# A change to a kernel

A Trainium2 kernel in raw Bass. Each change is traced through the code before it is run; then its result is given, and at the end why.

## The inputs

From the reference program:

~~~python
D_MODEL = 1024
BATCH = 1
SEQ = 512
DEPTH = 1
DEC_BATCH = 8
DEC_SEQ = 8
PAST_LEN = 256
PAGE_SIZE = 128
D_A = 512
CONV_W = 31
N_HEADS = 8
N_KV = 2
GROUP = N_HEADS // N_KV
HEAD_DIM = 64
D_ATT = N_HEADS * HEAD_DIM
N_IDX_HEADS = 4
D_IDX = 64
TOPK_MAX = 256
N_BUCKETS = 32
MAX_DIST = 128
Q_BLOCK = 128
D_C = 512
N_CGROUPS = 8
CHUNK = 128
N_EXPERTS = 16
N_GROUPS = 4
EXPERTS_PER_GROUP = N_EXPERTS // N_GROUPS
TOP_K_EXPERTS = 2
D_EXPERT = 512
ALPHA = (2 * DEPTH) ** 0.25
BETA = (8 * DEPTH) ** -0.25
LN_EPS = 1e-5
SPLIT_SIZES = [2 * D_A, D_ATT, N_KV * HEAD_DIM, N_KV * HEAD_DIM, N_IDX_HEADS * D_IDX, D_IDX, N_IDX_HEADS, 2 * D_C, 3 * D_MODEL]
SPLIT_OFFSETS = [int(o) for o in np.cumsum(SPLIT_SIZES)[:-1]]
D_IN = int(sum(SPLIT_SIZES))
kernel_name = "hybrid_conv_dsa_gmlp_moe_step"
~~~

The reference program's inputs, by name, type and shape:

~~~text
x_prompt: float32 [1, 512, 1024]
x_sample: float32 [8, 8, 1024]
cache_k: float32 [1, 20, 128, 2, 64]
cache_v: float32 [1, 20, 128, 2, 64]
cache_kidx: float32 [1, 20, 128, 64]
state_conv: float32 [1, 8, 30, 512]
page_table: int32 [8, 2]
c_prompt: float32 [1, 1024]
c_sample: float32 [8, 1024]
w_ada: float32 [1, 1024, 6144]
b_ada: float32 [1, 6144]
w_in: float32 [1, 1024, 6212]
b_in: float32 [1, 6212]
conv_k: float32 [1, 31, 512]
conv_b: float32 [1, 512]
lnA_g: float32 [1, 512]
lnA_b: float32 [1, 512]
lnC_g: float32 [1, 512]
lnC_b: float32 [1, 512]
w_s: float32 [1, 8, 128, 128]
b_s: float32 [1, 8, 128]
w_pa: float32 [1, 512, 1024]
w_pb: float32 [1, 512, 1024]
w_pc: float32 [1, 512, 1024]
w_o: float32 [1, 1024, 1024]
ln1_g: float32 [1, 1024]
ln1_b: float32 [1, 1024]
ln2_g: float32 [1, 1024]
ln2_b: float32 [1, 1024]
rel_table: float32 [32, 8]
w_router: float32 [1024, 16]
router_bias: float32 [16]
w_e_gate: float32 [1, 16, 1024, 512]
w_e_up: float32 [1, 16, 1024, 512]
w_e_down: float32 [1, 16, 512, 1024]
~~~

## The kernel

This version passes the check below. Parts that the changes do not touch are left out, as marked.

~~~python
import math
from contextlib import ExitStack
import numpy as np
import concourse.bass as bass
from concourse import mybir
F32 = mybir.dt.float32
I32 = mybir.dt.int32
ALU = mybir.AluOpType
ACT = mybir.ActivationFunctionType
AX = mybir.AxisListType
P = 128
D = 1024
KT = D // P
SEQ, NB, ST = 512, 8, 8
NS = NB * ST
NTOK = SEQ + NS
NT = 5
# ... lines 18 to 20 left out
DA, CW = 512, 31
# ... lines 22 to 25 left out
NE, NG, DE = 16, 4, 512
TOPK_P, TOPK_S = 128, 66
ALPHA = 2.0 ** 0.25
EPS = 1e-5
SLEN = 640
TABLE_END = 511
NEG, REPL, SELD = -1e30, -3e38, -2e38
# ... lines 33 to 38 stand in the diff
FIRST = [sum(NB_AT[:i]) for i in range(NE + 1)]
NBLK = FIRST[NE]
MIN_CAP = BLK * min(BLOCKS_OF)
MORE = -(-(NTOK - MIN_CAP) // TS)
TILES = -(-NBLK * BLK // TS)
NOV = 10
NHI = TILES + NOV
FAR_ROWS = TILES * TS
SLOTS = NHI * TS
FAR = 65536.0
C_A, C_AG, C_Q, C_K, C_V, C_QI, C_KI, C_WI, C_U, C_VV, C_G = 0, 512, 1024, 1536, 1664, 1792, 2048, 2112, 2116, 2628, 3140
# ... lines 50 to 56 stand in the diff
SLOT = 4096
GATED_AT = SLOT + SLOT // 2
A_CON = 0
A_RING = K_N
A_MG = A_RING + 3 * SLOT
A_HT = A_MG + 8 * NTOK
# ... lines 63 to 84 left out
A_SM = A_GT + 4 * HALF + 70
# ... lines 86 to 103 left out
A_QM = A_KTS + NB * PAST
A_VP = A_QM + 2 * (NB * P + P)
# ... lines 106 to 112 stand in the diff
A_H2 = A_R + 2 * D
A_H2T = A_H2 + 2 * D
A_RO = A_H2T + D
assert A_VP + 16 * P <= A_QK and A_HOT + 4 * P + 60 <= A_AE and A_RO + 1119 + R_ALL <= A_SM and SLEN <= NT * 512
A_G = A_BC
A_HG = A_G + 2 * D
A_DOWN3 = A_XR
A_HE = A_XR
A_HET = A_HE + 2 * DE
# ... lines 122 to 134 stand in the diff
        plan += [("acc", 2 * g, 0, 6), ("adp", g + 1), ("acc", 2 * g + 1, 0, 3), ("mT", g + 1), ("mod", g + 1), ("acc", 2 * g + 1, 3, 6)]
    plan += [("acc", 6, 0, 6)]
# ... lines 137 to 243 left out
class Steps:
    def __init__(self, eng, sem):
        self.eng, self.sem, self.n = eng, sem, 0
    def done(self, ins):
        ins.then_inc(self.sem, 1)
        self.n += 1
        return self.n
    def need(self, n=None):
        self.eng.wait_ge(self.sem, self.n if n is None else n)
    def link(self, ins):
        self.done(ins)
        self.need()
def build(nc, I, O, con_d, oh_d):
    tab_d = nc.dram_tensor("tables", [8, P, SLEN], F32).ap()
# ... lines 258 to 269 stand in the diff
        v = arena[:, at:at + n]
        if len(dims) == 2:
            v = v.rearrange("p (a b) -> p a b", b=dims[1])
        elif len(dims) == 3:
            v = v.rearrange("p (a b c) -> p a b c", b=dims[1], c=dims[2])
        elif len(dims) == 4:
            v = v.rearrange("p (a b c d) -> p a b c d", b=dims[1], c=dims[2], d=dims[3])
        return v
    con = V(A_CON, K_N)
    ident = con[:, K_ID:K_ID + P]
# ... lines 280 to 290 left out
    UN, VN = V(A_UN, NT, 512), V(A_VN, NT, 512)
    QT, KTT, QIT, KIT = V(A_QK, NC, NTOK), V(A_QK + 4 * NTOK, NTOK), V(A_QK + 5 * NTOK, 2, NTOK), V(A_QK + 7 * NTOK, NTOK)
    WS, BD, VA = V(A_WS, NCG, P), V(A_BD, NCG, NB, ST), V(A_VA, NT, P)
    PAR, PARH = V(A_PAR, NR), V(A_PAR + NR, NR)
# ... lines 295 to 297 left out
    BM, LP, PTT = V(A_BM, 2, 512), V(A_LP, 2, 512), V(A_PT, 2, 512)
    GT, PJ = V(A_GT, 2, HALF), V(A_GT + 2 * HALF, 2, HALF)
    sm = lambda o, n: arena[:, A_SM + o:A_SM + o + n]
    WI, MX8, STAT, MV, RSTD, NEGM, RSUM, RINV = sm(0, 20), sm(20, 8), sm(28, 12), sm(40, 2), sm(42, 1), sm(43, 2), sm(45, 2), sm(47, 2)
    VEPS, HALFN, BS2 = sm(49, 1), sm(50, 1), sm(51, 8)
# ... lines 303 to 318 left out
    X1, XR, R, H2, H2T = V(A_X1, NT, D), V(A_XR, 2, D), V(A_R, 2, D), V(A_H2, 2, D), V(A_H2T, KT, P)
# ... lines 320 to 322 left out
    SBUF_, SRES = V(r0 + 570, NT, 22), V(r0 + 680, NT, 22)
    RB, SUM5, SA, SB_, WGA, WGB = V(r0 + 790, 16), V(r0 + 806, 5), V(r0 + 811, 5), V(r0 + 816, 5), V(r0 + 821, 5), V(r0 + 826, 5)
# ... lines 325 to 349 stand in the diff
             "par": "T", "ck": "T", "ws": "T", "st": "T", "cT": "T", "mT": "T", "xT": "T", "xTs": "T", "kv": "T", "cvp": "T",
             "cvs": "T", "lnA1": "T", "lnA2": "T", "yc": "T", "pt": "T", "kit": "T", "kts": "T", "h2T": "T",
             "bd": "A", "oh": "A", "mix": "A", "dots": "A", "lg": "A", "pv": "A", "rt": "A", "cum": "A", "near": "A", "cnt": "A", "tk": None}
    ring_name = lambda key: "A" if key in EARLY[3:] else kinds[key[0]]
# ... lines 354 to 361 left out
    mm = Banks(banks[0:3], keys_of("M"), sem("mm_full"), [sem(f"mm_free{b}") for b in range(3)])
    tt = Banks(banks[3:5], keys_of("T"), sem("t_full"), [sem(f"t_free{b}") for b in range(2)])
    at = Banks(banks[5:8], keys_of("A"), sem("at_full"), [sem(f"at_free{b}") for b in range(3)])
# ... lines 365 to 375 left out
    whole_ring = arena[:, A_RING:A_RING + 3 * SLOT]
    wslot = lambda k: whole_ring[:, ring_at[k][0]:ring_at[k][0] + SLOT]
    def quarter_tiles(bank):
        return bank.rearrange("p (k n) -> p k n", n=P)
# ... lines 380 to 386 stand in the diff
    def each_further(eng, nov, one):
        with eng.If(nov > 0):
            with eng.Fori(0, NOV // 2) as i:
                for p in range(2):
                    with eng.If(nov > 2 * i + p):
                        one(2 * i + p, i, p)
    named = {}
    def ev(name):
        if name not in named:
            named[name] = sem(name)
        return named[name]
# ... lines 398 to 403 left out
    rows_of = lambda t: P if t < 4 else NS
# ... lines 405 to 505 left out
    def _(sp):
# ... lines 507 to 514 left out
        sp.dma_start(ints[0:1, I_PG:I_PG + 16], I["page_table"].rearrange("b g -> (b g)").unsqueeze(0)).then_inc(ev("page_ids"), 16)
# ... lines 516 to 522 left out
        def load_rows():
# ... lines 524 to 535 left out
            sp.dma_start(BC["lg"], I["ln1_g"].partition_broadcast(P)).then_inc(ev("rows_in"), 16)
            sp.dma_start(BC["lb"], I["ln1_b"].partition_broadcast(P)).then_inc(ev("rows_in"), 16)
        for _, what, n in sp_order:
            if what == "ring":
                if n < 2:
# ... lines 541 to 546 stand in the diff
                    sp.dma_start(W1[:, :, 128:132], w_in_cols(C_WI, C_WI + 4)).then_inc(ev("w132_in"), 16)
                load_weights(sp, n)
            elif what == "pages":
# ... lines 550 to 553 left out
                with sp.Fori(4 * n, 4 * n + 4) as g:
                    page = sp.value_load(ints[0:1, bass.ds(g, 1)], min_val=0, max_val=NPOOL - 1)
                    sp.dma_start(arena[:, bass.ds(g * P + A_KP, P)].rearrange("p (z d) -> p z d", z=2),
                                 I["cache_kidx"][0, bass.ds(page, 1)].rearrange("a s d -> (a s) d").unsqueeze(1).broadcast_to([P, 2, HD])).then_inc(ev("pages_in"), 16)
                    sp.dma_start(arena[:, bass.ds(g * P + A_VP, P)],
                                 I["cache_v"][0, bass.ds(page, 1)].rearrange("a s n d -> (a s) (n d)")).then_inc(ev("pages_in"), 16)
            elif what == "rows":
                load_rows()
            else:
                if n == 0:
                    sp.wait_ge(*tt.full(("kit", 3)))
                with sp.Fori(4 * n, 4 * n + 4) as g:
                    page = sp.value_load(ints[0:1, bass.ds(g, 1)], min_val=0, max_val=NPOOL - 1)
                    sp.dma_start(arena[:, bass.ds(g * P + A_KP, P)],
                                 I["cache_k"][0, bass.ds(page, 1)].rearrange("a s n d -> (a s) (n d)")).then_inc(ev("kpages_in"), 16)
        sp.wait_ge(ev("merged"), 48)
        sp.dma_start(WRT, I["w_router"].rearrange("(k p) e -> p k e", p=P)).then_inc(ev("router_in"), 16)
        sp.dma_start(RCON, con_d[:, K_N:K_ALL]).then_inc(ev("router_in"), 16)
        sp.dma_start(RB, I["router_bias"][0:1, :].partition_broadcast(P)).then_inc(ev("router_in"), 16)
# ... lines 573 to 584 left out
        sp.wait_ge(slot_out, rel[("wo", 1)])
        expert_weights(sp, 1, 3)
# ... lines 587 to 592 stand in the diff
            e = sp.value_load(ints[0:1, I_ORD + TURNS[i]:I_ORD + TURNS[i] + 1], min_val=0, max_val=NE - 1)
            z = 3 * (i % 2)
            sp.wait_ge(ev("hid_full"), FIRST[i - 1])
            if i == 9:
                sp.dma_start(BC2[:, 0, :], mod_d[0:1, 5 * D:6 * D].partition_broadcast(P)).then_inc(ev("rows2_in"), 16)
                sp.dma_start(BC2[0:NS, 1, :], bass.AP(mod_d.tensor, 6 * D + 5 * D, [[6 * D, NB], [0, ST], [1, D]])).then_inc(ev("rows2_in"), 16)
                sp.dma_start(BC2[:, 2, :], I["ln2_g"].partition_broadcast(P)).then_inc(ev("rows2_in"), 16)
                sp.dma_start(BC2[:, 3, :], I["ln2_b"].partition_broadcast(P)).then_inc(ev("rows2_in"), 16)
            expert_weights(sp, e, z)
            expert_weights(sp, e, z + 1)
            if i >= 3:
                sp.wait_ge(ev("dn_full"), FIRST[i - 2])
            else:
                sp.wait_ge(ev("weights_up"), 1)
            expert_down(sp, e, i % 3)
        sp.wait_ge(ev("further_known"), 1)
        nov = sp.value_load(ints[0:1, I_NOV:I_NOV + 1], min_val=0, max_val=NOV)
        def further_weights(s, i, p):
            e = sp.value_load(ints[0:1, bass.ds(s + I_E, 1)], min_val=0, max_val=NE - 1)
            sp.wait_ge(ev("hid_full"), s + (NBLK - 1))
            expert_weights(sp, e, 3 * p)
            expert_weights(sp, e, 3 * p + 1)
# ... lines 615 to 626 stand in the diff
        sp.wait_ge(ev("state_out"), 16)
        sp.wait_ge(ev("newv_out"), 16 * NT)
        sp.wait_ge(ev("vchunk_out"), 16)
    @block.gpsimd
    def _(pool):
        own = Steps(pool, ev("pool_own"))
        own.done(pool.memset(AE[:, :, 0:30], 0.0))
        own.done(pool.memset(HALFN, -0.5))
        def load_bada(n):
            if n >= 6:
                pool.wait_ge(ev("mod_row"), n - 5)
            pool.dma_start(bada_buf(n), I["b_ada"][:, 512 * n:512 * n + 512].partition_broadcast(9)).then_inc(ev(bada_in(n)[0]), 16)
# ... lines 639 to 641 left out
        def rstd(n, t=None):
            rstds[0] += 1
            pool.wait_ge(ev("var_ready"), rstds[0])
            pool.tensor_tensor(RSTD[0:n] if t is None else RSTDT[0:n, t:t + 1], VEPS[0:n], HALFN[0:n], ALU.pow).then_inc(ev("rstd_ready"), 1)
        for key in plan:
# ... lines 647 to 658 stand in the diff
                    for a, b, c in ((0, C_U, 1024), (1024, C_V, 128), (1152, C_WI, 4)):
                        pool.dma_start(BB[:, a:a + c], b_in[:, b:b + c].partition_broadcast(P)).then_inc(ev("biasb"), 16)
                    pool.dma_start(BB[:, 1156:1668], I["lnC_g"].partition_broadcast(P)).then_inc(ev("biasb"), 16)
                    pool.dma_start(BB[:, 1668:2180], I["lnC_b"].partition_broadcast(P)).then_inc(ev("biasb"), 16)
# ... lines 663 to 669 left out
            elif kind == "nat":
# ... lines 671 to 674 left out
                if what == "w":
# ... lines 676 to 678 left out
                    if t < 4:
                        dst = O["new_v_prompt"][0, 0, t * P:t * P + P].rearrange("s n d -> s (n d)")
                    else:
                        dst = O["new_v_sample"][0].rearrange("b s n d -> (b s) (n d)")
                    pool.dma_start(dst, VA[0:rows_of(t), t, :]).then_inc(ev("newv_out"), 16)
# ... lines 684 to 686 left out
                else:
# ... lines 688 to 691 left out
                    if t == 4:
                        pool.wait_ge(ev("v_full"), NT)
                        pool.dma_start(O["new_vchunk_sample"][0].rearrange("b t c -> (b t) c"), VN[0:NS, 4, :]).then_inc(ev("vchunk_out"), 16)
            elif kind == "lnA1":
                rstd(rows_of(key[1]))
            elif kind == "proj":
                _, x, f, h = key
                n = pair_no[(x, f, h)]
# ... lines 700 to 707 stand in the diff
                else:
                    own.link(pool.tensor_tensor(PJ[:, z, :], GT[:, z, :], PJ[:, z, :], ALU.mult))
# ... lines 710 to 726 left out
                    pool.wait_ge(ev("rows_in"), 16 * 9)
                rstd(n, t)
# ... lines 729 to 740 stand in the diff
            with pool.If(nov > s):
# ... lines 742 to 775 stand in the diff
        b_in = I["b_in"][0]
# ... lines 777 to 780 left out
        for n in range(NKV):
            act.dma_start(PRN[R_Q:R_Q + 4, n * HD:n * HD + HD],
                          b_in[C_Q + n * 256:C_Q + n * 256 + 256].rearrange("(c d) -> c d", d=HD)).then_inc(ev("small_in"), 16)
            act.dma_start(PRN[R_KI:R_KI + 1, n * HD:n * HD + HD], b_in[C_KI:C_KI + HD].unsqueeze(0)).then_inc(ev("small_in"), 16)
# ... lines 785 to 787 left out
        act.dma_start(PRN[NR:NR + 16, :], I["b_ada"][0, 0:2 * D].rearrange("(r n) -> r n", n=P)).then_inc(ev("small_in"), 16)
        act.dma_start(CKN[0:CW, :], I["conv_k"][0]).then_inc(ev("convk_in"), 16)
        def exps(u):
            i, c = units[u]
            if i != "s":
                k = P * (i + 1)
                for n in range(NKV):
                    act.wait_ge(ev("logits_up"), 2 * u + n + 1)
                    act.activation(LP[:, n, 0:k], LP[:, n, 0:k], ACT.Exp, bias=NEGM[:, n:n + 1], accum_out=RSUM[:, n:n + 1]).then_inc(ev("exp_done"), 1)
            else:
                act.wait_ge(ev("logits_up"), 32 + u - 15)
                act.activation(LP[:, 0, 0:320], LP[:, 0, 0:320], ACT.Exp, bias=NEGM[:, 0:1], accum_out=RSUM[:, 0:1]).then_inc(ev("exp_done"), 1)
        for key in plan:
# ... lines 801 to 845 left out
            elif kind == "fm" and key[1] != "a":
# ... lines 847 to 858 left out
                else:
                    dst, r = {"q": (QT[:, j], R_Q + j), "k": (KTT, R_K), "ki": (KIT, R_KI), "qi": (QIT[:, j % 2], R_QI + j)}[name]
# ... lines 861 to 878 left out
            elif kind in ("cvp", "cvs"):
                n, dst = (CW - 1, PTT[0:CW - 1, 0, :]) if kind == "cvp" else (NS, PTT[0:NS, 1, :])
# ... lines 881 to 890 left out
            elif kind == "nat":
# ... lines 892 to 898 left out
                else:
                    dst = UN if what == "u" else VN
# ... lines 901 to 906 left out
            elif kind == "lnA2":
# ... lines 908 to 910 left out
                for j in range(NJ):
                    if j == NJ - 1:
                        own.need()
                    last = act.activation(YT["A"][:, j, t * P:t * P + n], tt.tile(key)[:, j * P:j * P + n], ACT.Silu,
                                          bias=PAR[:, R_LB + j:R_LB + j + 1], scale=PAR[:, R_LG + j:R_LG + j + 1])
# ... lines 916 to 934 left out
            elif kind == "h2T":
# ... lines 936 to 941 left out
                act.activation(H2T[:, 4 * h:4 * h + 4, 0:n], src[:, :, 0:n], ACT.Copy).then_inc(tt.free(key), 1)
                if h == 1:
                    act.wait_ge(ev("r_known"), t + 1)
                    act.activation(X1[0:n, t, :], R[0:n, t % 2, :], ACT.Identity, bias=NMRT[0:n, t:t + 1], scale=RSTDT[0:n, t:t + 1]).then_inc(ev("x1_up"), 1)
            elif kind == "rt":
# ... lines 947 to 949 left out
                act.activation(TH[0:n, t, :], at.tile(key)[0:n, 0:NE], ACT.Tanh, scale=0.5).then_inc(at.free(key), 1)
        def rows_up(g, z):
            act.wait_ge(ev("gt_full"), g + 1)
            act.activation(HG[:, z, 0:4, :], quarter_tiles(banks[3]), ACT.Copy).then_inc(ev("gt_a"), 1)
        rows_up(0, 0)
        act.activation(HG[:, 0, 4:8, :], quarter_tiles(banks[4]), ACT.Copy).then_inc(ev("gt_b"), 1)
        for b in range(NBLK + 2):
            if b < NBLK:
                act.wait_ge(ev("hid_full"), b + 1)
                act.activation(HEB[:, b % 3, :], banks[b % 3][:, 0:P], ACT.Silu).then_inc(ev("he_silu"), 1)
            if b in tile_behind:
                g = tile_behind[b]
# ... lines 962 to 995 stand in the diff
        link, done, need = own.link, own.done, own.need
        ts, tt_, stt = dve.tensor_scalar, dve.tensor_tensor, dve.scalar_tensor_tensor
# ... lines 998 to 1001 left out
        def aggregate(n, width):
            stats_n[0] += 1
            link(dve.bn_aggr(MV[0:n], STAT[0:n, 0:width]))
            ts(VEPS[0:n], MV[0:n, 1:2], EPS, None, ALU.add).then_inc(ev("var_ready"), 1)
            dve.wait_ge(ev("var_ready"), stats_n[0])
            dve.wait_ge(ev("rstd_ready"), stats_n[0])
        def conv():
# ... lines 1009 to 1013 left out
            for j in range(NJ):
                ts(ACC[:, j, 0:SEQ], AES[:, j, 0:SEQ], CK[:, j, 0:1], PAR[:, R_CB + j:R_CB + j + 1], ALU.mult, ALU.add).then_inc(conv_n, 1)
            for j in range(NJ):
                ts(acc_s[j], old_s(j, 0), CK[:, j, 0:1], PAR[:, R_CB + j:R_CB + j + 1], ALU.mult, ALU.add).then_inc(conv_n, 1)
# ... lines 1018 to 1092 left out
        def place_tokens(ps):
# ... lines 1094 to 1105 left out
            dve.sem_inc(ev("order_known"), 1)
# ... lines 1107 to 1119 left out
            link(tt_(EQ, SLM, to_all(CAP), ALU.is_gt))
# ... lines 1121 to 1123 left out
            link(stt(EQ, SLM, -FAR, MSK, ALU.add, ALU.mult))
            link(dve.tensor_reduce(SA, EQ, AX.X, ALU.min))
# ... lines 1126 to 1141 stand in the diff
            link(dve.tensor_reduce(SUM5, GATE, AX.X, ALU.add))
            link(dve.reciprocal(SUM5, SUM5))
            link(tt_(GATE, GATE, SUM5.unsqueeze(2).broadcast_to([P, NT, NE]), ALU.mult))
            for s_, w_ in ((SA, WGA), (SB_, WGB)):
                link(tt_(EQ, SLM, s_.unsqueeze(2).broadcast_to([P, NT, NE]), ALU.is_equal))
# ... lines 1147 to 1149 left out
            tt_(OHW, OHW, WGAB.unsqueeze(2).broadcast_to([P, 2 * NT, NHI]), ALU.mult).then_inc(ev("rows_weighted"), 1)
        def further_tiles():
# ... lines 1152 to 1159 left out
            dve.sem_inc(ev("further_known"), 1)
        for key in plan:
# ... lines 1162 to 1218 left out
            elif kind == "fm" and key[1] == "a":
# ... lines 1220 to 1229 left out
                bias = PAR[:, R_A + j:R_A + j + 1]
# ... lines 1231 to 1377 left out
            elif kind == "wo":
# ... lines 1379 to 1405 left out
                if h == 1:
# ... lines 1407 to 1412 left out
                    for z in range(2):
                        c2 = slice(512 * z, 512 * z + 512)
                        stt(h2[:, c2], h2[:, c2], rs, BC["sh" + pick][0:n, c2], ALU.mult, ALU.add).then_inc(ev("h2_ready"), 1)
                    ts(NMRT[0:n, t:t + 1], mean, rs, -1.0, ALU.mult, ALU.mult).then_inc(ev("r_known"), 1)
# ... lines 1417 to 1419 left out
            elif kind == "near":
# ... lines 1421 to 1425 left out
                else:
                    link(tt_(NEAR, NEAR, ps[:, 0:1], ALU.add))
                    link(dve.tensor_copy(ints[:, I_L:I_L + 1], NEAR))
                    dve.sem_inc(ev("first_list"), 1)
                dve.sem_inc(at.free(key), 1)
            if kind == "rt":
                route(key[1])
# ... lines 1433 to 1447 stand in the diff
        def finish_x1(n):
            t = n // 2
            x1 = X1[0:rows_of(t), t, :]
            if n % 2 == 0:
                link(stt(x1, x1, ALPHA, BC["lg"][0:rows_of(t)], ALU.mult, ALU.mult))
            else:
                link(stt(x1, BC["lb"][0:rows_of(t)], ALPHA, x1, ALU.mult, ALU.add))
        for b in range(NBLK + 1):
# ... lines 1456 to 1460 left out
            if b < NBLK:
                dve.wait_ge(ev("he_silu"), b + 1)
                tt_(HEB[:, b % 3, :], HEB[:, b % 3, :], banks[b % 3][:, P:2 * P], ALU.mult).then_inc(ev("he_ready"), 1)
                if 6 <= b < 6 + 2 * NT:
                    if b == 6:
# ... lines 1466 to 1471 stand in the diff
            if b in tile_behind:
                g = tile_behind[b]
                rows_up(g, g % 2)
            if b >= 1:
                dve.wait_ge(ev("flip_full"), b)
                dve.tensor_copy(HETB[:, (b - 1) % 2], banks[5][:, 0:P].rearrange("p (c t) -> p c t", t=BLK)).then_inc(ev("het_up"), 1)
            if b == 2:
                spread_up()
        nov = dve.value_load(ints[0:1, I_NOV:I_NOV + 1], min_val=0, max_val=NOV)
        def further(s, i, p):
            rows_up(s + TILES, far_buf(p))
            dve.wait_ge(ev("he_silu"), s + (NBLK + 1))
            tt_(HE[:, p, :], HE[:, p, :], banks[1], ALU.mult).then_inc(ev("he_ready"), 1)
# ... lines 1485 to 1506 stand in the diff
            for k, (a, b) in enumerate(pairs_):
                last = pe.matmul(out, a, b, start=k == 0, stop=k == len(pairs_) - 1)
            return last
        def flip(out, src):
            return pe.transpose(out, src, ident[0:src.shape[0], 0:src.shape[0]])
# ... lines 1512 to 1541 left out
        for key in plan:
# ... lines 1543 to 1833 left out
            for lk in released:
                if last_use[lk] == pos[key]:
                    pe.wait_ge(ring_of.full_sem, ring_of.at[key] + 1)
                    pe.sem_inc(slot_out, 1)
        def row_list():
            pe.wait_ge(ev("slots_ready"), 1)
            pe.wait_ge(ev("gt_a"), 1)
            group(banks[3][:, 0:NHI], [(OHL[0:rows_of(t), NT * c + t, :], OHH[0:rows_of(t), NT * c + t, :]) for c in range(2) for t in range(NT)]).then_inc(ev("lst_full"), 1)
        def row_weights():
            pe.wait_ge(ev("rows_weighted"), 1)
            pe.wait_ge(ev("gt_b"), 1)
            group(banks[4][:, 0:NHI], [(OHL[0:rows_of(t), NT * c + t, :], OHW[0:rows_of(t), NT * c + t, :]) for c in range(2) for t in range(NT)]).then_inc(ev("wts_full"), 1)
# ... lines 1846 to 1855 stand in the diff
            if positive(g):
                pe.wait_ge(ev("gt_a"), g)
                pe.wait_ge(ev("gt_b"), g)
            for k in range(KT):
                last = pe.transpose(banks[3 + k // 4][:, (k % 4) * P:(k % 4) * P + P], G[:, z, k:D:KT], ident)
            last.then_inc(ev("gt_full"), 1)
        def hidden(b):
# ... lines 1863 to 1875 left out
            last.then_inc(ev("hid_full"), 1)
# ... lines 1877 to 1913 left out
        nov = pe.value_load(ints[0:1, I_NOV:I_NOV + 1], min_val=0, max_val=NOV)
        def further(s, i, p):
# ... lines 1916 to 1935 left out
            group(banks[7], [(HET[:, p, k, :], w[:, k, 512:D]) for k in range(NJ)]).then_inc(ev("dn_full"), 1)
# ... lines 1937 to 1944 left out
def constants():
# ... lines 1946 to 1953 left out
    c[0:ST, K_E8:K_E8 + P] = np.arange(ST)[:, None] == f % ST
    c[:, K_BLK:K_BLK + NB] = row // ST == np.arange(NB)[None, :]
    c[:, K_KEY:K_KEY + NE] = -np.arange(NE)[None, :] + 1e6 * np.maximum(2 - np.arange(NE), 0)
    c[:, K_NUM:K_NUM + NE] = np.arange(NE)
    c[:, K_BASE:K_BASE + NE] = [BLK * FIRST[TURNS.index(r)] - 1 for r in range(NE)]
# ... lines 1959 to 1964 stand in the diff
    c[:, K_N + R_LO:] = np.arange(TS) - TS
    return c
INPUTS = ["x_prompt", "x_sample", "cache_k", "cache_v", "cache_kidx", "state_conv", "page_table", "c_prompt", "c_sample",
          "w_ada", "b_ada", "w_in", "b_in", "conv_k", "conv_b", "lnA_g", "lnA_b", "lnC_g", "lnC_b", "w_s", "b_s",
          "w_pa", "w_pb", "w_pc", "w_o", "ln1_g", "ln1_b", "ln2_g", "ln2_b", "rel_table", "w_router", "router_bias",
# ... lines 1970 to 1975 left out
def kernel(**inputs):
# ... lines 1977 to 1979 left out
    arrays, I, O = {}, {}, {}
    for name in INPUTS:
# ... lines 1982 to 1985 left out
        I[name] = nc.dram_tensor("in_" + name, a.shape, mybir.dt.from_np(a.dtype), kind="ExternalInput").ap()
    for name, a in (("constants", constants()), ("buckets", buckets())):
        arrays[name] = a
        I[name] = nc.dram_tensor(name, a.shape, F32, kind="ExternalInput").ap()
    for name, shape in OUTPUTS:
        O[name] = nc.dram_tensor(name, shape, F32, kind="ExternalOutput").ap()
# ... lines 1992 to 1994 left out
~~~

## The check

Each version is built for the chip and then run in the instruction-level simulator with its race detector on. The run must end, and the outputs must be finite and agree with the reference within bounds. A version can fail by a data race, a semaphore race, a deadlock, NaN or inf, wrong values, a read of memory that it has not written, or a refusal by the build. The simulator fills memory that was never written with NaN and refuses most reads of bytes that still belong to an earlier tile. The race detector takes semaphore waits and drains, with what follows from them, as order. Queue order serves between TensorE's matmuls and transposes, except in the row-tile case below; on another engine it does not order a compute instruction's write after an earlier compute instruction's read, whatever the distance. It also counts as data races, when nothing orders them, two engines on one PSUM bank and 32-partition quadrant, reads included; two matmuls from different row tiles of one tiling mode into one bank and quadrant; and two Pool instructions in which different Q7 cores both read or both write the same 16 partitions, the cores being counted from each operand's start partition. A wait on an engine's compute instruction covers its earlier compute instructions. Most reads of SBUF or PSUM bytes last written under another tensor's name are refused, padding included.

## Change 1, to the kernel above

~~~diff
--- before.py
+++ after.py
@@ -33,6 +33,7 @@
 BIG = 1e30
 TS = 128
 BLK = 32
+YRS = 4
 TURNS = [0, 1, 2, 11, 3, 12, 4, 13, 5, 6, 7, 8, 14, 9, 10, 15]
 BLOCKS_OF = [3, 3, 5, 5, 4, 4, 3, 3, 3, 3, 3, 2, 2, 2, 2, 2]
 NB_AT = [BLOCKS_OF[r] for r in TURNS]
@@ -50,7 +51,7 @@
 D_IN = 6212
 NW = 132
 R_A, R_Q, R_K, R_QI, R_KI, R_G, R_CB, R_LG, R_LB, R_BS, NR = 0, 8, 12, 13, 15, 16, 40, 44, 48, 52, 60
-K_ID, K_PEN, K_TRI, K_ONE, K_PENS, K_E8, K_BLK, K_KEY, K_NUM, K_BASE, K_CAP, K_TOK, K_STEP, K_N = 0, 128, 256, 384, 512, 576, 704, 712, 728, 744, 760, 776, 784, 794
+K_ID, K_PEN, K_TRI, K_ONE, K_PENS, K_E8, K_BLK, K_KEY, K_NUM, K_BASE, K_CAP, K_TOK, K_STEP, K_DEST, K_LEFT, K_QTR, K_N = 0, 128, 256, 384, 512, 576, 704, 712, 728, 744, 760, 776, 784, 794, 804, 805, 806
 R_LT, R_THR, R_HI, R_LO = 0, NE * NE, NE * NE + MORE, NE * NE + MORE + NHI + 1
 R_ALL = R_LO + TS
 K_ALL = K_N + R_ALL
@@ -106,7 +107,7 @@
 A_RING2 = A_HT
 A_BC = A_AE
 A_X1 = A_BC + 8 * D
-assert 2 * NT * 23 + 732 <= D
+assert 2 * NT * 23 + 784 <= D
 A_HOT = A_RING2 + 3 * SLOT
 A_XR = A_X1 + NT * D
 A_R = A_XR + 2 * D
@@ -122,13 +123,14 @@
 A_Y = A_HET + 2 * DE
 assert A_Y + 2 * D <= A_DOWN3 + SLOT
 A_YR = A_MG
-A_HEB = A_YR + 2 * max(BLOCKS_OF) * 256
+A_HEB = A_YR + YRS * 256
 A_HETB = A_HEB + 3 * P
 assert A_HETB + 2 * P <= A_MG + 4 * D
 A_GA = A_RING2
 A_BC2 = A_HG + 2 * D
 assert A_BC2 + 4 * D <= A_X1
-A_O = A_H2
+A_O = A_RING
+assert NT * D <= 2 * SLOT
 def make_plan():
     plan = [("cT",), ("adp", 0), ("par",), ("mT", 0)] + [("xT", f) for f in range(KT)] + [("xTs",), ("mod", 0)]
     for g in range(3):
@@ -258,12 +260,12 @@
     row_d = nc.dram_tensor("table_rows", [8, SLEN], F32).ap()
     mod_d = nc.dram_tensor("mod", [9, 6 * D], F32).ap()
     h2_d = nc.dram_tensor("h2", [NTOK, D], F32).ap()
-    y_d = nc.dram_tensor("expert_rows", [SLOTS, D], F32).ap()
+    y_d = nc.dram_tensor("expert_rows", [2 * SLEN + P, D], F32).ap()
     with ExitStack() as ctx:
         build_in(nc, ctx, I, O, con_d, oh_d, row_d, tab_d, mod_d, h2_d, y_d)
 def build_in(nc, ctx, I, O, con_d, oh_d, row_d, tab_d, mod_d, h2_d, y_d):
     arena = ctx.enter_context(nc.sbuf_tensor("arena", [P, A_END], F32))
-    ints = ctx.enter_context(nc.sbuf_tensor("ints", [P, 96], I32))
+    ints = ctx.enter_context(nc.sbuf_tensor("ints", [P, 160], I32))
     sem = lambda name: ctx.enter_context(nc.semaphore(name))
     def V(at, *dims):
         n = int(np.prod(dims))
@@ -325,25 +327,25 @@
     SLM, EQ = V(r0 + 831, NT, NE), V(r0 + 911, NT, NE)
     WRT = V(r0 + 991, KT, NE)
     CNT, OVER, BEFORE, TEXP = sm(92, 16), sm(108, 16), sm(124, 16), sm(140, 16)
-    TOTAL, NMEAN, SQUARES, RSTD2 = sm(28, 5), sm(33, 5), sm(62, 5), sm(67, 5)
+    TOTAL, NMEAN, SQUARES, RSTD2, EPSN = sm(28, 5), sm(33, 5), sm(62, 5), sm(67, 5), sm(38, 1)
     RCON = V(r0 + 1119, R_ALL)
     OHL, GE, OHH = V(A_XR, 2 * NT, TS), V(A_XR + 2 * NT * TS, 2 * NT, NHI + 1), V(A_XR + 2 * NT * (TS + NHI + 1), 2 * NT, NHI)
     SAB, HIS = V(r0 + 811, 2 * NT), V(A_XR + 2 * NT * (TS + 2 * NHI + 1), 2 * NT)
     CMP, CMP2 = V(A_H2T, NE, NE), V(A_H2T + 256, NE, NE)
     KEY, NUM, BASE, CAP, ORD = (V(A_H2T + 512 + 16 * k, NE) for k in range(5))
-    ZERO = V(A_MG + 4 * D, 512)
-    WSL, WBLK, OHW = V(A_H2T + 640, NHI), V(A_H2T + 672, 4 * TILES), V(A_H2T + 732, 2 * NT, NHI)
+    WSD, WBLK, OHW = V(A_H2T + 640, 2, NHI), V(A_H2T + 692, 4 * TILES), V(A_H2T + 784, 2 * NT, NHI)
+    WSL, DST, LIST, LTMP, DBLK = WSD[:, 0, :], WSD[:, 1, :], V(A_H2T, NHI), V(A_H2T + 32, NHI), V(A_H2T + 64, 4 * TILES)
     WGAB = V(r0 + 821, 2 * NT)
     HOT, SUMM = V(A_HOT, 2, 2, P), V(A_HOT + 4 * P, 3, NE)
     AT01, OK01, NEAR = V(A_HOT + 4 * P + 48, 2), V(A_HOT + 4 * P + 50, 2), V(A_HOT + 4 * P + 52, 1)
     RSTDT, NMRT = sm(0, 5), sm(5, 5)
     GMK = sm(62, 20)
     GM8 = sm(84, 8)
-    I_PG, I_SA, I_SB, I_L, I_NOV, I_E, I_ORD = 0, 16, 21, 26, 52, 54, 64
+    I_PG, I_L, I_NOV, I_E, I_ORD, I_FAR, I_DEST = 0, 26, 52, 54, 64, 80, 90
     G, HG, HE, HET, YO = V(A_G, 2, D), V(A_HG, 2, KT, P), V(A_HE, 2, DE), V(A_HET, 2, 4, P), V(A_Y, 2, D)
-    YR, HEB, HETB = V(A_YR, 2, max(BLOCKS_OF), 256), V(A_HEB, 3, P), V(A_HETB, 2, 4, BLK)
+    YR, HEB, HETB = V(A_YR, YRS, 256), V(A_HEB, 3, P), V(A_HETB, 2, 4, BLK)
     gate_up = [arena[:, a:a + 2 * SLOT].rearrange("p (z k n) -> p z k n", z=2, k=KT) for a in (A_RING2, A_RING)]
-    GAT, BC2, OUT = V(A_GA, NT, D), V(A_BC2, 4, D), V(A_O, 2, D)
+    GAT, BC2, OUT = V(A_GA, NT, D), V(A_BC2, 4, D), V(A_O, NT, D)
     banks = [ctx.enter_context(nc.psum_tensor(f"bank{b}", [P, 512], F32))[:, :] for b in range(8)]
     plan = full_plan()
     kinds = {"mod": None, "acc": None, "adp": "T", "ada": "M", "fm": "M", "nat": "M", "gate": "M", "proj": "M", "wo": "M",
@@ -380,7 +382,9 @@
     def positive(x):
         return type(x) is not int or x > 0
     turn_of = [i for i in range(NE) for _ in range(NB_AT[i])]
-    STORED = [16 * sum(NB_AT[i % 2:i + 1:2]) for i in range(NE)]
+    stored = lambda d: (ev(f"yo_out{d % YRS}"), 16 * (d // YRS + 1))
+    far_stored = lambda i, p: (ev(f"yo_out{p}"), i * 16 + stored(max(d for d in range(NBLK) if d % YRS == p))[1])
+    stored_by = lambda n: [stored(max(d for d in range(n) if d % YRS == z)) for z in range(YRS)]
     tile_behind = {max(4 * g - 2, 3): g for g in range(1, TILES)}
     far_buf = lambda p: (p + TILES) % 2
     far_had = lambda p: (TILES + 1 - far_buf(p)) // 2
@@ -541,6 +545,7 @@
                     continue
                 if n == 3:
                     sp.wait_ge(ev("table_rows"), 16)
+                    sp.dma_start(O["y_prompt"][0, 0:3 * P, :], I["ln2_b"].partition_broadcast(3 * P)).then_inc(ev("y_based"), 16)
                     sp.dma_start(tab_d, row_d.unsqueeze(1).broadcast_to([8, P, SLEN])).then_inc(ev("table_out"), 16)
                     sp.dma_start(O["new_conv_sample"][0, :, 0:CW - 1 - ST, :], I["state_conv"][0, :, ST:CW - 1, :]).then_inc(ev("state_out"), 16)
                     sp.dma_start(W1[:, :, 0:128], w_in_cols(C_V, C_V + 128)).then_inc(ev("w132_in"), 16)
@@ -587,6 +592,7 @@
         expert_weights(sp, 1, 4)
         sp.wait_ge(ev("h2_ready"), 2 * NT)
         sp.dma_start(h2_d[SEQ:NTOK, :], H2[0:NS, 0, :]).then_inc(ev("h2_out0"), 16)
+        sp.wait_ge(ev("rows_gathered0"), 16)
         expert_down(sp, 1, 1)
         sp.wait_ge(ev("order_known"), 1)
         for i in range(2, NE):
@@ -615,12 +621,22 @@
             sp.wait_ge(ev("dn_full"), s + (NBLK - 1))
             expert_down(sp, e, 1 - p)
         each_further(sp, nov, further_weights)
+        sp.wait_ge(ev("hid_full"), FIRST[NE - 1])
+        for done_ in stored_by(FIRST[NE - 1]):
+            sp.wait_ge(*done_)
+        with sp.If(nov > 0):
+            for done_ in stored_by(NBLK):
+                sp.wait_ge(*done_)
+        for s in range(NOV):
+            with sp.If(nov > s):
+                sp.wait_ge(*far_stored(s // 2 + 1, s % 2))
         for t in range(NT):
-            sp.wait_ge(ev("out_ready"), t + 1)
+            sp.dma_start(GAT[0:rows_of(t), t, :], y_d[t * P:t * P + rows_of(t), :]).then_inc(ev(f"first_in{t}"), 16)
+        for t in (3, 4):
+            sp.wait_ge(ev("out_ready"), t - 2)
             dst = O["y_prompt"][0, t * P:t * P + P, :] if t < 4 else O["y_sample"].rearrange("b t f -> (b t) f")
-            sp.dma_start(dst, GAT[0:rows_of(t), t, :]).then_inc(ev(f"y_stored{t % 2}"), 16)
-        sp.wait_ge(ev("y_stored0"), 16 * 3)
-        sp.wait_ge(ev("y_stored1"), 16 * 2)
+            sp.dma_start(dst, OUT[0:rows_of(t), t, :]).then_inc(ev("y_stored"), 16)
+        sp.wait_ge(ev("y_stored"), 16 * NT)
         sp.wait_ge(ev("kv_out0"), 32 * 3)
         sp.wait_ge(ev("kv_out1"), 32 * 2)
         sp.wait_ge(ev("cv_out"), 16 * (1 + NB))
@@ -647,12 +663,6 @@
             kind = key[0]
             if kind == "ada":
                 n = key[1]
-                if n == 8:
-                    own.link(pool.memset(ZERO, 0.0))
-                    pool.dma_start(y_d[FAR_ROWS:SLOTS].rearrange("(p n) (h d) -> p (n h) d", p=P, d=512),
-                                   ZERO.unsqueeze(1).broadcast_to([P, NOV * TS * 2 // P, 512])).then_inc(ev("far_zeroed"), 16)
-                    pool.dma_start(y_d[NBLK * BLK:FAR_ROWS].rearrange("p (h d) -> p h d", d=512),
-                                   ZERO[0:FAR_ROWS - NBLK * BLK].unsqueeze(1).broadcast_to([FAR_ROWS - NBLK * BLK, 2, 512])).then_inc(ev("far_zeroed"), 16)
                 if n == 4:
                     pool.wait_ge(*tt.full(("adp", 3)))
                     b_in = I["b_in"]
@@ -700,8 +710,6 @@
                 z, cols = n % 2, slice(h * HALF, h * HALF + HALF)
                 pool.wait_ge(*mm.taken(("gate", x, f, h)))
                 own.link(pool.tensor_scalar(GT[:, z, :], GT[:, z, :], 1.0, None, ALU.add))
-                if (x, f, h) == ("A", KT - 1, 0):
-                    pool.wait_ge(ev("far_zeroed"), 32)
                 pool.wait_ge(*mm.taken(key))
                 if x == "A":
                     pool.tensor_tensor(MG[:, f, cols], GT[:, z, :], PJ[:, z, :], ALU.mult).then_inc(ev("merged"), 1)
@@ -729,12 +737,23 @@
         pool.wait_ge(ev("first_list"), 1)
         pool.wait_ge(ev("h2_out0"), 16 * 3)
         pool.wait_ge(ev("h2_out1"), 16 * 2)
-        for g in range(TILES):
+        def gather(g):
             if g == 1:
                 pool.wait_ge(ev("list_int"), 1)
             if g >= 2:
                 pool.wait_ge(ev("gt_full"), g - 1)
             pool.indirect_dma_start(G[:, g % 2, :], None, h2_d, bass.IndirectOffsetOnAxis(ints[:, I_L + g:I_L + g + 1], 0)).then_inc(ev(f"rows_gathered{g % 2}"), 16)
+        gather(0)
+        gather(1)
+        quarters = y_d.rearrange("r (c f) -> (r c) f", c=4)
+        for d in range(NBLK):
+            if d == 0:
+                pool.wait_ge(ev("weights_up"), 1)
+            for g in range(2, TILES):
+                if d == max(4 * g - 10, 1):
+                    gather(g)
+            pool.wait_ge(ev("yo_up"), d + 1)
+            pool.indirect_dma_start(quarters, bass.IndirectOffsetOnAxis(ints[:, I_DEST + d:I_DEST + d + 1], 0), YR[:, d % YRS, :], None).then_inc(stored(d)[0], 16)
         pool.wait_ge(ev("further_known"), 1)
         nov = pool.value_load(ints[0:1, I_NOV:I_NOV + 1], min_val=0, max_val=NOV)
         for s in range(NOV):
@@ -742,34 +761,25 @@
                 pool.wait_ge(ev("gt_full"), TILES + s - 1)
                 z, c = far_buf(s % 2), I_L + TILES + s
                 pool.indirect_dma_start(G[:, z, :], None, h2_d, bass.IndirectOffsetOnAxis(ints[:, c:c + 1], 0)).then_inc(ev(f"rows_gathered{z}"), 16)
-        pool.wait_ge(ev("yo_out0"), STORED[14])
-        pool.wait_ge(ev("yo_out1"), STORED[13])
-        with pool.If(nov > 0):
-            pool.wait_ge(ev("yo_out1"), STORED[15])
-        for s in range(NOV):
-            with pool.If(nov > s):
-                pool.wait_ge(ev(f"yo_out{s % 2}"), STORED[14 + s % 2] + 16 * (s // 2 + 1))
-        def first_rows(t):
-            n = rows_of(t)
-            pool.indirect_dma_start(GAT[0:n, t, :], None, y_d,
-                                    bass.IndirectOffsetOnAxis(ints[0:n, I_SA + t:I_SA + t + 1], 0)).then_inc(ev(f"first_in{t}"), 16)
-        def second_rows(t):
-            n = rows_of(t)
-            if t == 0:
-                pool.wait_ge(ev("yo_out1"), STORED[15])
-            pool.wait_ge(ev(f"first_in{t}"), 16)
-            pool.indirect_dma_start(GAT[0:n, t, :], None, y_d, bass.IndirectOffsetOnAxis(ints[0:n, I_SB + t:I_SB + t + 1], 0),
-                                    compute_op=ALU.add).then_inc(ev(f"pair_in{t}"), 16)
-        for t in range(NT + 2):
-            if t < NT:
-                first_rows(t)
-            if t >= 2:
-                second_rows(t - 2)
+                pool.wait_ge(ev("yo_up"), NBLK + s + 1)
+                c = I_FAR + s
+                pool.indirect_dma_start(y_d, bass.IndirectOffsetOnAxis(ints[:, c:c + 1], 0), YO[:, s % 2, :], None).then_inc(ev(f"yo_out{s % 2}"), 16)
+        for done_ in stored_by(NBLK):
+            pool.wait_ge(*done_)
         for t in range(NT):
             n = rows_of(t)
-            pool.wait_ge(ev("last_squares"), t + 1)
-            own.link(pool.tensor_scalar(RSTD2[0:n, t:t + 1], SQUARES[0:n, t:t + 1], 1.0 / D, EPS, ALU.mult, ALU.add))
-            pool.tensor_tensor(RSTD2[0:n, t:t + 1], RSTD2[0:n, t:t + 1], HALFN[0:n], ALU.pow).then_inc(ev("last_rstd"), 1)
+            pool.wait_ge(ev(f"first_in{t}"), 16)
+            pool.dma_start(GAT[0:n, t, :], y_d[SLEN + t * P:SLEN + t * P + n, :], accum_op=ALU.add).then_inc(ev(f"pair_in{t}"), 16)
+        for t in range(NT + 1):
+            if t < NT:
+                n = rows_of(t)
+                pool.wait_ge(ev("last_var"), t + 1)
+                pool.tensor_tensor(RSTD2[0:n, t:t + 1], SQUARES[0:n, t:t + 1], HALFN[0:n], ALU.pow).then_inc(ev("last_rstd"), 1)
+            if 1 <= t <= 3:
+                if t == 1:
+                    pool.wait_ge(ev("y_based"), 16)
+                pool.wait_ge(ev("scaled"), t)
+                pool.dma_start(O["y_prompt"][0, t * P - P:t * P, :], OUT[:, t - 1, :], accum_op=ALU.add).then_inc(ev("y_stored"), 16)
     @block.scalar
     def _(act):
         own = Steps(act, ev("act_own"))
@@ -962,34 +972,34 @@
                 rows_up(g, g % 2)
             d = b - 2
             if d >= 0:
-                i = turn_of[d]
                 act.wait_ge(ev("dn_full"), d + 1)
-                if i >= 2 and d == FIRST[i]:
-                    act.wait_ge(ev(f"yo_out{i % 2}"), STORED[i - 2])
+                if d >= YRS:
+                    act.wait_ge(*stored(d - YRS))
                 if d == 0:
                     act.wait_ge(ev("weights_up"), 1)
-                y = YR[:, i % 2, d - FIRST[i], :]
-                act.activation(y, banks[6 + d % 2][:, 0:256], ACT.Copy, scale=WBLK[:, d:d + 1]).then_inc(ev("yo_up"), 1)
-                act.wait_ge(ev("yo_up"), d + 1)
-                act.dma_start(bass.AP(y_d.tensor, d * BLK * D, [[256, 4], [D, BLK], [1, 256]]), y).then_inc(ev(f"yo_out{i % 2}"), 16)
+                act.activation(YR[:, d % YRS, :], banks[6 + d % 2][:, 0:256], ACT.Copy, scale=WBLK[:, d:d + 1]).then_inc(ev("yo_up"), 1)
         nov = act.value_load(ints[0:1, I_NOV:I_NOV + 1], min_val=0, max_val=NOV)
         def further(s, i, p):
             rows_up(s + TILES, far_buf(p))
             act.wait_ge(ev("hid_full"), s + (NBLK + 1))
             act.activation(HE[:, p, :], banks[0], ACT.Silu).then_inc(ev("he_silu"), 1)
-            act.wait_ge(ev("far_zeroed"), 32)
             act.wait_ge(ev("dn_full"), s + (NBLK + 1))
-            act.wait_ge(ev(f"yo_out{p}"), 16 * i + STORED[14 + p])
+            act.wait_ge(*far_stored(i, p))
             w = WSL[:, bass.ds(s + TILES, 1)]
             own.done(act.activation(YO[:, p, 0:512], banks[6], ACT.Copy, scale=w))
             act.activation(YO[:, p, 512:D], banks[7], ACT.Copy, scale=w).then_inc(ev("yo_up"), 1)
-            act.wait_ge(ev("yo_up"), s + (NBLK + 1))
-            act.dma_start(y_d[bass.ds(s * TS + FAR_ROWS, TS), :], YO[:, p, :]).then_inc(ev(f"yo_out{p}"), 16)
         each_further(act, nov, further)
         for t in range(NT):
             n = rows_of(t)
             act.wait_ge(ev("row_mean"), t + 1)
-            act.activation(G[0:n, t % 2, :], GAT[0:n, t, :], ACT.Square, bias=NMEAN[0:n, t:t + 1], accum_out=SQUARES[0:n, t:t + 1]).then_inc(ev("last_squares"), 1)
+            act.activation(G[0:n, t % 2, :], GAT[0:n, t, :], ACT.Square, bias=NMEAN[0:n, t:t + 1], scale=1.0 / 32, accum_out=SQUARES[0:n, t:t + 1]).then_inc(ev("last_squares"), 1)
+            act.wait_ge(ev("last_squares"), t + 1)
+            act.activation(SQUARES[0:n, t:t + 1], SQUARES[0:n, t:t + 1], ACT.Identity, bias=EPSN[0:n]).then_inc(ev("last_var"), 1)
+            if 1 <= t <= 3:
+                z = OUT[:, t - 1, :]
+                act.wait_ge(ev("last_rstd"), t)
+                act.wait_ge(ev("less_mean"), t)
+                act.activation(z, z, ACT.Copy, scale=RSTD2[:, t - 1:t]).then_inc(ev("scaled"), 1)
     @block.vector
     def _(dve):
         own = Steps(dve, ev("dve_own"))
@@ -1126,16 +1136,12 @@
             link(ts(SA, SA, FAR, None, ALU.add))
             link(tt_(SLM, SLM, MSK, ALU.mult))
             link(dve.tensor_reduce(SB_, SLM, AX.X, ALU.max))
-            done(dve.tensor_copy(ints[:, I_SA:I_SA + NT], SA))
-            link(dve.tensor_copy(ints[:, I_SB:I_SB + NT], SB_))
             link(tt_(GE, SAB.unsqueeze(2).broadcast_to([P, 2 * NT, NHI + 1]), RCON[:, R_HI:R_LO].unsqueeze(1).broadcast_to([P, 2 * NT, NHI + 1]), ALU.is_ge))
             link(dve.tensor_reduce(HIS, GE, AX.X, ALU.add))
             link(stt(HIS, HIS, -float(TS), SAB, ALU.mult, ALU.add))
             done(tt_(OHH, GE[:, :, 0:NHI], GE[:, :, 1:NHI + 1], ALU.subtract))
             link(tt_(OHL, HIS.unsqueeze(2).broadcast_to([P, 2 * NT, TS]), RCON[:, R_LO:].unsqueeze(1).broadcast_to([P, 2 * NT, TS]), ALU.is_equal))
-            tokens = con[:, K_TOK:K_TOK + NT].unsqueeze(2).broadcast_to([P, NT, NHI])
-            done(tt_(OHH[:, 0:NT], OHH[:, 0:NT], tokens, ALU.mult))
-            link(tt_(OHH[:, NT:2 * NT], OHH[:, NT:2 * NT], tokens, ALU.mult))
+            link(tt_(OHH, OHH, con[:, K_DEST:K_DEST + 2 * NT].unsqueeze(2).broadcast_to([P, 2 * NT, NHI]), ALU.mult))
             dve.sem_inc(ev("slots_ready"), 1)
         def weigh_rows():
             link(tt_(GATE, TH, MSK, ALU.mult))
@@ -1433,15 +1439,26 @@
         place_tokens(at.tile(("cnt",)))
         def list_up():
             dve.wait_ge(ev("lst_full"), 1)
-            link(dve.tensor_copy(ints[:, I_L + 1:I_L + NHI], banks[3][:, 1:NHI]))
+            link(dve.tensor_copy(LIST, banks[3][:, 0:NHI]))
+            link(ts(LTMP, LIST, SLEN + 0.5, -float(SLEN), ALU.is_gt, ALU.mult))
+            link(stt(LTMP, LIST, -1.0, LTMP, ALU.add, ALU.add))
+            link(ts(LTMP, LTMP, 0.0, None, ALU.max))
+            link(dve.tensor_copy(ints[:, I_L + 1:I_L + NHI], LTMP[:, 1:NHI]))
             dve.sem_inc(ev("list_int"), 1)
+            link(ts(LTMP, LIST, 0.0, con[:, K_LEFT:K_LEFT + 1], ALU.is_equal, ALU.mult))
+            link(stt(DST, LIST, -1.0, LTMP, ALU.add, ALU.add))
+            link(dve.tensor_copy(ints[:, I_FAR:I_FAR + NOV], DST[:, TILES:NHI]))
+            dve.sem_inc(ev("places_known"), 1)
             further_tiles()
         def weights_up():
             dve.wait_ge(ev("wts_full"), 1)
             dve.tensor_copy(WSL, banks[4][:, 0:NHI]).then_inc(ev("rows_weights"), 1)
         def spread_up():
             dve.wait_ge(ev("spread_full"), 1)
-            dve.tensor_copy(WBLK.rearrange("p (g q) -> p q g", q=4), banks[3][:, 64:64 + 4 * TILES].rearrange("p (q g) -> p q g", q=4)).then_inc(ev("weights_up"), 1)
+            both = banks[3][:, 64:64 + 8 * TILES].rearrange("p (q z g) -> p z q g", q=4, z=2)
+            done(dve.tensor_copy(WBLK.rearrange("p (g q) -> p q g", q=4), both[:, 0]))
+            link(ts(DBLK.rearrange("p (g q) -> p q g", q=4), both[:, 1], 4.0, con[:, K_QTR:K_QTR + 1], ALU.mult, ALU.add))
+            dve.tensor_copy(ints[:, I_DEST:I_DEST + 4 * TILES], DBLK).then_inc(ev("weights_up"), 1)
         def rows_up(g, z):
             dve.wait_ge(ev("gt_full"), g + 1)
             dve.tensor_copy(HG[:, z, 4:8, :], quarter_tiles(banks[4])).then_inc(ev("gt_b"), 1)
@@ -1466,6 +1483,7 @@
                         dve.wait_ge(ev("x1_up"), NT)
                     finish_x1(b - 6)
                 if b == NBLK - 6:
+                    done(dve.memset(EPSN, EPS))
                     dve.wait_ge(ev("rows2_in"), 64)
                     done(ts(BC2[:, 0, :], BC2[:, 0, :], 1.0, None, ALU.add))
                     link(ts(BC2[0:NS, 1, :], BC2[0:NS, 1, :], 1.0, None, ALU.add))
@@ -1485,22 +1503,20 @@
             dve.wait_ge(ev("flip_full"), s + (NBLK + 1))
             dve.tensor_copy(HET[:, p, :, :], quarter_tiles(banks[5])).then_inc(ev("het_up"), 1)
         each_further(dve, nov, further)
-        for t in range(NT + 1):
-            if t < NT:
-                n, a, m = rows_of(t), GAT[0:rows_of(t), t, :], NMEAN[0:rows_of(t), t:t + 1]
-                dve.wait_ge(ev(f"pair_in{t}"), 16)
-                link(tt_(a, a, BC2[0:n, 0 if t < 4 else 1, :], ALU.mult))
-                link(dve.tensor_tensor_reduce(out=a, in0=a, in1=X1[0:n, t, :], scale=1.0, scalar=0.0, op0=ALU.add, op1=ALU.add,
-                                              accum_out=TOTAL[0:n, t:t + 1]))
-                ts(m, TOTAL[0:n, t:t + 1], -1.0 / D, None, ALU.mult).then_inc(ev("row_mean"), 1)
-                dve.wait_ge(ev("row_mean"), t + 1)
-                done(stt(OUT[0:n, t % 2, :], a, m, BC2[0:n, 2, :], ALU.add, ALU.mult))
-            if t >= 1:
-                d = t - 1
-                n = rows_of(d)
-                need(own.n - (1 if t < NT else 0))
-                dve.wait_ge(ev("last_rstd"), d + 1)
-                stt(GAT[0:n, d, :], OUT[0:n, d % 2, :], RSTD2[0:n, d:d + 1], BC2[0:n, 3, :], ALU.mult, ALU.add).then_inc(ev("out_ready"), 1)
+        for t in range(NT):
+            n, a, m = rows_of(t), GAT[0:rows_of(t), t, :], TOTAL[0:rows_of(t), t:t + 1]
+            dve.wait_ge(ev(f"pair_in{t}"), 16)
+            link(tt_(a, a, BC2[0:n, 0 if t < 4 else 1, :], ALU.mult))
+            link(dve.tensor_tensor_reduce(out=a, in0=a, in1=X1[0:n, t, :], scale=1.0, scalar=0.0, op0=ALU.add, op1=ALU.add, accum_out=m))
+            ts(NMEAN[0:n, t:t + 1], m, -1.0 / (32 * D), None, ALU.mult).then_inc(ev("row_mean"), 1)
+            link(ts(m, m, -1.0 / D, None, ALU.mult))
+            stt(OUT[0:n, t, :], a, m, BC2[0:n, 2, :], ALU.add, ALU.mult).then_inc(ev("less_mean"), 1)
+        for t in (3, 4):
+            n = rows_of(t)
+            dve.wait_ge(ev("less_mean"), t + 1)
+            dve.wait_ge(ev("last_rstd"), t + 1)
+            z = OUT[0:n, t, :]
+            stt(z, z, RSTD2[0:n, t:t + 1], BC2[0:n, 3, :], ALU.mult, ALU.add).then_inc(ev("out_ready"), 1)
     @block.tensor
     def _(pe):
         def group(out, pairs_):
@@ -1846,10 +1862,11 @@
         def spread():
             pe.wait_ge(ev("rows_weights"), 1)
             pe.wait_ge(ev("list_int"), 1)
+            pe.wait_ge(ev("places_known"), 1)
             for q in range(4):
                 for c in range(4):
-                    last = pe.matmul(banks[3][BLK * c:BLK * c + BLK, 64 + q * TILES:64 + q * TILES + TILES], ident[:, q * BLK:q * BLK + BLK], WSL[:, 0:TILES],
-                                     start=True, stop=True)
+                    out = banks[3][BLK * c:BLK * c + BLK, 64 + 2 * q * TILES:64 + 2 * (q + 1) * TILES].rearrange("p (z g) -> p z g", z=2)
+                    last = pe.matmul(out, ident[:, q * BLK:q * BLK + BLK], WSD[:, :, 0:TILES], start=True, stop=True)
             last.then_inc(ev("spread_full"), 1)
         def gathered(g, z, had):
             pe.wait_ge(ev(f"rows_gathered{z}"), had)
@@ -1959,6 +1976,9 @@
     c[:, K_CAP:K_CAP + NE] = [BLK * n for n in BLOCKS_OF]
     c[:, K_TOK:K_TOK + NT] = p + P * np.arange(NT)[None, :]
     c[:, K_STEP:K_STEP + NOV] = np.arange(NOV)[None, :]
+    c[:, K_DEST:K_DEST + 2 * NT] = p + P * np.arange(2 * NT)[None, :] + 1
+    c[:, K_LEFT:K_LEFT + 1] = p + 2 * SLEN + 1
+    c[:, K_QTR:K_QTR + 1] = p // BLK
     c[:, K_N + R_LT:K_N + R_THR] = (np.arange(NE)[:, None] > np.arange(NE)[None, :]).reshape(1, -1)
     c[:, K_N + R_THR:K_N + R_HI] = TS * np.arange(MORE)
     c[:, K_N + R_HI:K_N + R_LO] = TS * np.arange(NHI + 1)
~~~

### Trace

1. Hunks in order.
 - `YRS = 4`; constants `K_DEST`, `K_LEFT`, `K_QTR` added, so `K_N` goes from 794 to 806.
 - `A_YR` ring shrinks to 4 tiles of 256; `A_O` moves to `A_RING`; `y_d` becomes [1408, 1024]; `ints` becomes 160 wide.
 - Views `EPSN`, `WSD`, `DST`, `LIST`, `LTMP`, `DBLK` and columns `I_FAR`, `I_DEST` are new.
 - Helpers `stored`, `far_stored`, `stored_by` use semaphores `yo_out0..3`.
 - SP writes ln2_b into three output tiles (`y_based`), waits `rows_gathered0`, loads `GAT` plainly and stores tiles 3 and 4.
 - Pool loses the zeroing, interleaves gathers with scatters, adds the second rows and accumulates tiles 0..2 into the output.
 - ACT fills `YR`, adds EPS and scales tiles 0..2. DVE builds destinations (bank 3 read) and has a new final loop.
 - PE `spread` writes both weights and destinations to bank 3.

2. Sizes. `BLOCKS_OF` sums to 49, so NBLK = 49, TILES = 13, NHI = 23. `I_L` ends at 49, below 52; `I_FAR` covers 80..89; `I_DEST` covers 90..141 of 160. In `A_H2T`, WSD is 640..685, WBLK 692..743, OHW 784..1013 of 1024. LIST 0..22, LTMP 32..54, DBLK 64..115 do not meet. Arena growth is 48 bytes.

3. Are destinations right? `K_DEST` gives token+1 for the first slot and token+641 for the second. `list_up` subtracts 640 where LIST > 640.5, then 1, and clamps at 0. An empty slot has LIST 0 and DST = -1 + p + 1281 = p + 1280, at most 1407. The quarter index is 4*DST + p//32, at most 5631 of 5632 rows. YR partition 32c+r carries quarter c, matching the old store's `[[256, 4], [D, BLK], [1, 256]]`. This closes.

4. Does `spread` fit? Columns 64..167 of bank 3, 26 per matmul, all with full-height stationaries, so only column tiles differ. WSL is ordered by `rows_weights`, DST by `places_known`, and the earlier DVE read of bank 3 is linked before `list_int`. `weights_up` comes from the last of the two DVE reads of the spread result. The PE wait that guards the next transpose is in left-out lines.

5. Can scatters collide on spare rows? Blocks d and d+4 share rows 1280+32(d%4)+r. ACT waits `stored(d - YRS)` before writing YR, and Pool waits `yo_up` d+1, so scatter d follows completion of d-4. Block 4 waits yo_out0 >= 16; block 48 waits 192. Other residues use other spare rows. Far tiles 0 and 1 can be in flight together and could both hit spare rows, but only where overflow is present; the inputs' `nov` is not shown.

6. Can Pool deadlock on interleaved gathers? gather(2) comes at d=1, gather(3) at d=2, gather(4) at d=6, gather(12) at d=38. gather(4) needs gt_full 3. Scatter 5 before it needed yo_up 6, from ACT's b=7, after `rows_up(2)` at b=6 had waited gt_full 3. Gather(3) needs gt_full 2, which ACT had seen in b=3 before yo_up 2. Tile 12 is needed at b=46, well after d=38. No cycle. SP's `rows_gathered0` wait needs gather(0), whose last input store `h2_out0` SP itself issued one line earlier.

7. Are first rows read too early? SP waits blocks below FIRST[15]=47: counts 192 (44), 192 (45), 192 (46), 176 (43). A token's first slot is its minimum slot, so one in block 47 or 48 implies a far second slot, hence nov > 0, where `stored_by(NBLK)` is waited. Second rows wait `stored_by(NBLK)` and `first_in`, which follows the far waits. `hid_full` 47 frees `A_RING2` for GAT. OUT in `A_RING` is written after `pair_in`, hence after every hidden block. This closes.

8. Final statistics. ACT squares x/32 + NMEAN with NMEAN = -total/(32*1024), and the sum is the variance. EPSN (column 38) lies in old STAT, long finished, and its memset precedes `row_mean` on DVE. ACT waits `last_squares` before the in-place EPS add, and Pool waits `last_var`. With t=1, ACT posts last_var 2 before waiting last_rstd 1, already posted by Pool's trip 0; Pool then waits scaled 1. The last such trip, t=3, is alike. No cycle.

9. Output accumulation. Pool waits `y_based` before adding, and each 128-row tile is added once. SP stores only tiles 3 and 4. The final `y_stored` wait is 80 = five completions, so no partial set meets it. The Trainium skill's DMA page puts accumulate on GpSimd, which holds here.

10. The DVE final loop, t=0, `m` = `TOTAL[0:128, 0:1]`. `tensor_tensor_reduce` writes m and is linked. Then
`ts(NMEAN[0:n, t:t + 1], m, -1.0 / (32 * D), None, ALU.mult).then_inc(ev("row_mean"), 1)` reads m. The next line is
`link(ts(m, m, -1.0 / D, None, ALU.mult))`, which overwrites m. Is there a wait between? The removed loop had `dve.wait_ge(ev("row_mean"), t + 1)` there and never overwrote TOTAL; the new loop has neither wait nor drain there. `link` waits only after its own instruction has been issued, so it orders the write with what follows, not with the preceding read.

11. Can anything else order that read before that write? The preceding link covers only the reduce. ACT's wait on `row_mean` orders ACT, not DVE. The check states that queue order on an engine other than TensorE does not order a write after an earlier read. So the read of TOTAL[:,0] by the NMEAN instruction and the write by its successor are unordered, and the same pair recurs for t=1..4. The values would probably survive a simple in-order pipeline.

12. Neighbours. The following `stt` reads m after the link, so that is ordered. The later in-place `stt(z, z, ...)` for t=3,4 waits `less_mean`. ACT's in-place `z` waits `less_mean` and `last_rstd`. The list lines overwriting LTMP are each linked. `spread_up` writes disjoint tiles.

13. Weighing: the TOTAL write after an unwaited read occurs on every run and every schedule. The far-tile spare-row overlap is only possible, under overflow. Deadlock, index range and values close. The forecast is a data race on TOTAL in the vector engine's last loop.

Verdict before the run: it fails with a data race (chance of passing: 6 in 100).

### Result

The version failed with a semaphore race.

~~~text
SemaphoreRace: SP (I-904) increments semaphore 177:y_stored from 48 to 64 and is not ordered after Pool (I-11167)'s wait for it >= 48, which can be met by Pool (I-1773) (incremented it to 16), Pool (I-1777) (incremented it to 32), Pool (I-1781) (incremented it to 48) and also by Pool (I-1777) (incremented it to 32), Pool (I-1781) (incremented it to 48) and this update: on hardware the wait may pass after either.
~~~

## Trying a fix

The message sets SP's store, which takes `y_stored` from 48 to 64, against a Pool wait for 48. Pool's three accumulates (I-1773, I-1777, I-1781) make that 48. No printed Pool line waits on it, so the wait is likely one that the build adds for Pool's own DMAs. SP's tile 3 store needs only `out_ready`, so its 16 can arrive before I-1773's and the wait passes on a wrong set: 16 + 16 + 16. The change put both issuers on one semaphore. SP's wait for 80 is sound, Pool's partial wait is not. Each issuer needs its own semaphore, which keeps the stores unordered as intended. Separately, step 10's pair remains: `ts(m, m, ...)` overwrites `TOTAL` after an unwaited read; a `row_mean` wait orders it.

~~~diff
--- before.py
+++ after.py
@@ -636,6 +636,7 @@
             sp.wait_ge(ev("out_ready"), t - 2)
             dst = O["y_prompt"][0, t * P:t * P + P, :] if t < 4 else O["y_sample"].rearrange("b t f -> (b t) f")
-            sp.dma_start(dst, OUT[0:rows_of(t), t, :]).then_inc(ev("y_stored"), 16)
-        sp.wait_ge(ev("y_stored"), 16 * NT)
+            sp.dma_start(dst, OUT[0:rows_of(t), t, :]).then_inc(ev("y_stored0"), 16)
+        sp.wait_ge(ev("y_stored"), 16 * 3)
+        sp.wait_ge(ev("y_stored0"), 16 * 2)
         sp.wait_ge(ev("kv_out0"), 32 * 3)
         sp.wait_ge(ev("kv_out1"), 32 * 2)
@@ -1510,4 +1511,5 @@
             link(dve.tensor_tensor_reduce(out=a, in0=a, in1=X1[0:n, t, :], scale=1.0, scalar=0.0, op0=ALU.add, op1=ALU.add, accum_out=m))
             ts(NMEAN[0:n, t:t + 1], m, -1.0 / (32 * D), None, ALU.mult).then_inc(ev("row_mean"), 1)
+            dve.wait_ge(ev("row_mean"), t + 1)
             link(ts(m, m, -1.0 / D, None, ALU.mult))
             stt(OUT[0:n, t, :], a, m, BC2[0:n, 2, :], ALU.add, ALU.mult).then_inc(ev("less_mean"), 1)
~~~

Only Pool's three accumulates now raise `y_stored`, to 48, so both waits for 48 need all of them. SP's two stores raise `y_stored0` to 32, and its wait needs both. The `row_mean` wait follows its own increment and cannot block. One semaphore is added, still fewer than the two removed store semaphores plus `far_zeroed` allowed before. The main risk is a hidden fault in the scatters or the early reads of `y_d`. Chance of passing: 80 in 100.

The patched version passed the check.

The run confirms that splitting `y_stored` by issuer cures the semaphore race, with every overlap of stores kept; it was not run on a chip. The added `row_mean` wait is order that the message did not ask for, and no run tested it alone. The forecast's "still fewer" is wrong: the change took out three semaphores but brought in eight, `less_mean` and `scaled` among them. The source of Pool's wait was a guess.

## Why change 1 failed

The deciding rule is the message's: an increment able to stand in for a counted one must be ordered after the wait or after the counted increments. The Trainium skill's DMA page likewise warns that, when DMAs in flight share a semaphore, a wait for part of their sum can be met by the increments of a DMA that it did not mean to count.

On a chip Pool's wait could pass early, but SP's wait for `16 * NT` = 80 still needs all five stores, so likely only the checker objects (not run).

The trace in hindsight. Step 9 went wrong. It closed with "no partial set meets it", which is right for 80, but assumed that SP's was the only wait. It never asked which engines increment `y_stored`, although the printed lines show Pool and SP both doing so, and the removed lines had SP alone on `y_stored0` and `y_stored1`. Tracing `last_rstd` 4 to `out_ready` 1 would have shown that SP's store can overtake Pool's third.

Step 10 rightly saw no wait between the `NMEAN` read and `link(ts(m, m, -1.0 / D, None, ALU.mult))`, but steps 11 and 13 made a data race there the forecast. The failing run named none, and the patched version has a wait there, so no run shown bears that forecast out. The further-tile overlap of step 5 also stands in the patched version, which passed. Step 4 also slips: `weights_up` comes from the copy of `DBLK` into `ints`, which does not read bank 3; the `link` on the `DBLK` line before it covers both reads, so nothing breaks. The counts in steps 5, 7 and 9 hold on recount.

To carry over. When a change moves some of a group of DMA stores to another engine, list which engines increment each completion semaphore and every wait on it, not only the final wait for the full sum. Where a wait counts less than the sum because it leaves out another engine's increments, order those after the wait or after the counted increments, or give each engine its own semaphore.
